# A change to a kernel

A Trainium2 kernel in raw Bass. Each change is traced through the code before it is run; then its result is given, and at the end why.

## The inputs

From the reference program:

~~~python
D_MODEL = 1024
BATCH = 1
SEQ = 256
DEPTH = 1
CHUNK = 64
N_META = 16
Q_BLOCK = 128
ROPE_THETA = 10000.0
NORM_EPS = 1e-6
NEG_INF = -1e30
FOX_HEADS = 8
FOX_HEAD_DIM = 64
DSA_HEADS = 8
Q_RANK = 256
KV_RANK = 128
QK_NOPE_DIM = 64
QK_ROPE_DIM = 32
V_HEAD_DIM = 64
IDX_HEADS = 4
IDX_HEAD_DIM = 64
IDX_ROPE_DIM = 32
IDX_TOPK_MAX = 256
N_EXPERTS = 32
TOP_K = 4
D_EXPERT = D_MODEL
SWIGLU_ALPHA = 1.702
SWIGLU_LIMIT = 7.0
EXPERT_BLOCK = 128
FOX_WIDTH = FOX_HEADS * FOX_HEAD_DIM
DSA_WIDTH = DSA_HEADS * V_HEAD_DIM
IN_SPLITS = (FOX_WIDTH, FOX_WIDTH, FOX_WIDTH, FOX_HEADS, Q_RANK, KV_RANK, QK_ROPE_DIM, IDX_HEAD_DIM, IDX_HEADS, D_MODEL, D_MODEL)
D_IN = sum(IN_SPLITS)
kernel_name = 'hybrid_fox_dsa_moe_meta_layer'
_drawn_inputs = setup_inputs
def setup_inputs(seed: int = 0) -> dict:
    key = jax.random.key(seed)
    ks = jax.random.split(key, 24)
    f32 = jnp.float32
    L = DEPTH
    def nrm(k, shape, scale):
        return jax.random.normal(k, shape, f32) * scale
    def gain(k, shape):
        return 1.0 + 0.02 * jax.random.normal(k, shape, f32)
    return {
        'x': nrm(ks[0], (BATCH, SEQ, D_MODEL), 1.0),
        'meta_tokens': nrm(ks[1], (N_META, D_MODEL), 1.0),
        'norm_mix_g': gain(ks[2], (L, D_MODEL)),
        'w_in': nrm(ks[3], (L, D_MODEL, D_IN), D_MODEL ** -0.5),
        'b_forget': nrm(ks[4], (L, FOX_HEADS), 0.1),
        'q_norm_g': gain(ks[5], (L, Q_RANK)),
        'w_uq': nrm(ks[6], (L, Q_RANK, DSA_HEADS * (QK_NOPE_DIM + QK_ROPE_DIM)), Q_RANK ** -0.5),
        'kv_norm_g': gain(ks[7], (L, KV_RANK)),
        'w_uk': nrm(ks[8], (L, DSA_HEADS, QK_NOPE_DIM, KV_RANK), KV_RANK ** -0.5),
        'w_uv': nrm(ks[9], (L, DSA_HEADS, KV_RANK, V_HEAD_DIM), KV_RANK ** -0.5),
        'w_qidx': nrm(ks[10], (L, Q_RANK, IDX_HEADS * IDX_HEAD_DIM), Q_RANK ** -0.5),
        'kidx_ln_g': gain(ks[11], (L, IDX_HEAD_DIM)),
        'kidx_ln_b': nrm(ks[12], (L, IDX_HEAD_DIM), 0.02),
        'w_branch_a': nrm(ks[13], (L, FOX_WIDTH, D_MODEL), FOX_WIDTH ** -0.5),
        'w_branch_b': nrm(ks[14], (L, DSA_WIDTH, D_MODEL), DSA_WIDTH ** -0.5),
        'w_out': nrm(ks[15], (L, D_MODEL, D_MODEL), D_MODEL ** -0.5),
        'norm_ffn_g': gain(ks[16], (L, D_MODEL)),
        'w_router': nrm(ks[17], (L, D_MODEL, N_EXPERTS), D_MODEL ** -0.5),
        'b_router': nrm(ks[18], (L, N_EXPERTS), 0.01),
        'w_gate_up': nrm(ks[19], (L, N_EXPERTS, D_MODEL, 2 * D_EXPERT), D_MODEL ** -0.5),
        'b_gate_up': nrm(ks[20], (L, N_EXPERTS, 2 * D_EXPERT), 0.01),
        'w_down': nrm(ks[21], (L, N_EXPERTS, D_EXPERT, D_MODEL), D_EXPERT ** -0.5),
        'b_down': nrm(ks[22], (L, N_EXPERTS, D_MODEL), 0.01),
        'norm_final_g': gain(ks[23], (D_MODEL,)),
    }
def setup_inputs(seed=0):
    import zlib
    import numpy as np
    out = dict(_drawn_inputs(seed))
    spreads = {}
    factors = {'kv_norm_g': 3.241, 'b_gate_up': 8.0, 'b_down': 8.0, 'norm_final_g': 2.904}
    for name, (base, spread) in spreads.items():
        noise = np.random.default_rng([zlib.crc32(name.encode()), seed]).standard_normal(out[name].shape)
        drawn = base * np.exp(spread * noise) if base else spread * noise
        out[name] = jnp.asarray(drawn.astype(out[name].dtype))
    for name, factor in factors.items():
        out[name] = (out[name] * factor).astype(out[name].dtype)
    return out
~~~

## The kernel

This version passes the check below. Parts that the changes do not touch are left out, as marked.

~~~python
import concourse.bass as bass
from concourse import mybir
from contextlib import ExitStack
P = 128
D = 1024
SEQ = 256
META = 16
KEYS = META + SEQ
CH = D // P
HEADS = 8
HD = 64
NOPE, ROPE = 64, 32
QK = NOPE + ROPE
QRANK, KVRANK = 256, 128
IH, ID = 4, 64
TOPK_SEL = 64
EXPERTS, TOPK = 32, 4
ARENA = 31800
CAP = 64
PAIRS = EXPERTS // 2
RCOLS = EXPERTS + 2
# ... lines 22 to 26 left out
MID = 8 + QRANK + KVRANK + ROPE + ID + IH
# ... lines 28 to 31 left out
TILES = [(P, META), (P, META + P), (META, 0)]
WIDTH = [META + P, META + 2 * P]
K_ID, K_LT, K_ONE, K_FM, K_CM, K_IOTA, K_COS, K_SIN = 0, 128, 256, 384, 656, 928, 992, 1040
K_THR = 1088
KCOLS = 1092
SLOT = 2048
NSLOT = 8
MIX_LOADS = 24
GU_ROWS = 4
DN_ROWS = 2 * GU_ROWS
EWIDTH = GU_ROWS * 2 * D
ESLOT = 2 * NSLOT * SLOT // EWIDTH
GU_LOADS = CH // GU_ROWS
EXPERT_LOADS = GU_LOADS + 1
PASS_LOADS = EXPERTS * EXPERT_LOADS
PASS_USES = PASS_LOADS // ESLOT
QUARTERS = 4
QWIDTH = EWIDTH // QUARTERS
UNROLL = 2
TURN_LOADS = 2 * UNROLL * EXPERT_LOADS
# ... lines 52 to 58 stand in the diff
V_MIX, V_FFN, V_Q, V_KV, V_ROWS = 0, 8, 16, 18, 19
LATENT = 32
def mixer_jobs():
# ... lines 62 to 93 left out
def build(nc, x, meta, w_in, b_forget, w_uq, w_uk, w_uv, w_qidx, kln_g, kln_b, w_a, w_b, w_out,
# ... lines 95 to 97 left out
    ALU, ACT, AX = mybir.AluOpType, mybir.ActivationFunctionType, mybir.AxisListType
# ... lines 99 to 102 left out
    with ctx:
        def sb(name, cols, dt=f32):
            return ctx.enter_context(nc.sbuf_tensor(name, [P, cols], dt))
        def sem(name):
            return ctx.enter_context(nc.semaphore(name))
        ring = sb("ring", NSLOT * SLOT)
        kst = sb("kst", KCOLS)
        h1 = sb("h1", 2 * D)
        vraw = sb("vraw", P)
        vT = sb("vT", V_ROWS)
        biasT = sb("biasT", 16 * EXPERTS)
        wr = sb("wr", CH * EXPERTS)
        bfor = sb("bfor", HEADS)
        klng = sb("klng", ID)
        klnb = sb("klnb", ID)
# ... lines 118 to 124 stand in the diff
        npi = sb("npi", 1, i32)
        arena = sb("arena", ARENA)
        at = [0]
        def take(n):
            at[0] += n
            assert at[0] <= ARENA, at[0]
            return arena[:, at[0] - n:at[0]]
# ... lines 132 to 150 left out
        at[0] = tail = max(at[0], 15 * D)
# ... lines 152 to 182 left out
        at[0] = 0
        hs = take(2 * D).rearrange("p (t n) -> p t n", t=2)
        gl = take(2 * D)
        hT = gl.rearrange("p (c k) -> p c k", c=CH)
        fin = gl.rearrange("p (t n) -> p t n", t=2)
# ... lines 188 to 193 stand in the diff
        pickg = take(4 * P).rearrange("p (e t j) -> p e t j", e=2, t=2)
        gz = take(2 * EXPERTS).rearrange("p (t e) -> p t e", t=2)
        assert at[0] <= freed
        at[0] = freed
        bdn = take(D)[0:EXPERTS, :]
        yr = take(512)
        pickgT = take(2 * P)
        gT = take(2 * P)[0:EXPERTS, :]
        kept = take(KEPT * D)
        assert at[0] <= tail
        ident = kst[:, K_ID:K_ID + P]
# ... lines 205 to 212 left out
        psum = ctx.enter_context(nc.psum_tensor("psum", [P, 8 * 512], f32))
        bank = [psum[:, n * 512:(n + 1) * 512] for n in range(8)]
        def banks(a, b):
            return psum[:, a * 512:b * 512]
# ... lines 217 to 228 left out
        slot_loaded = [sem(f"slot{n}_loaded") for n in range(NSLOT)]
        wide_loaded = [sem(f"wide_slot{n}_loaded") for n in range(ESLOT)]
        wide_used = [sem(f"wide_slot{n}_used") for n in range(ESLOT)]
# ... lines 232 to 238 stand in the diff
        s_ss = sem("x_squares_summed")
        s_ms = sem("x_mean_square_ready")
        s_sd = sem("x_deviation_ready")
# ... lines 242 to 269 left out
        s_rkt = sem("rank_table_ready")
        s_rmx = sem("router_maximum_ready")
        s_rex = sem("router_exp_ready")
# ... lines 273 to 282 stand in the diff
        s_pick = sem("pick_ready")
        s_pkg = sem("gated_picks_ready")
        s_gath = sem("pair_gathered")
        s_xg = sem("gathered_in_sbuf")
        s_pgf = sem("gated_pick_transposed")
        s_pgt = sem("gated_pick_in_sbuf")
        s_glu = sem("glu_clamped")
        s_lin = sem("linear_part_out_of_psum")
        s_sig = sem("sigmoid_ready")
        s_act = sem("activation_ready")
        s_y = sem("down_rows_in_sbuf")
        s_sc = sem("rows_scattered")
        s_acc = [sem(f"rows_of_tile{t}_added") for t in range(2)]
# ... lines 296 to 302 stand in the diff
        s_moe = sem("vector_expert_step")
        block = ctx.enter_context(nc.Block())
        def job_bank(name):
            return bank[JOB[name] % ROT]
# ... lines 307 to 310 left out
        def fill_end(last, name):
            last.then_inc(filled[JOB[name] % ROT], 1)
        def wait_filled(eng, name):
            eng.wait_ge(filled[JOB[name] % ROT], JOB[name] // ROT + 1)
        def empty_end(last, name):
            last.then_inc(emptied[JOB[name] % ROT], 1)
        def wait_emptied(eng, name):
            eng.wait_ge(emptied[JOB[name] % ROT], JOB[name] // ROT + 1)
        def slot_done(eng, tb, o):
            idx = GU_LOADS + o
            eng.wait_ge(wide_used[idx % ESLOT], tb * (QUARTERS * TURN_USES) + QUARTERS * (idx // ESLOT + 1))
# ... lines 322 to 327 left out
        def eslot(k):
            home, n = divmod(k % ESLOT, ESLOT // 2)
            return (ring if home else more)[:, n * EWIDTH:(n + 1) * EWIDTH]
# ... lines 331 to 344 left out
        def _(sp):
            sp.dma_start(h1[:, 0:D], x[0, 0:P, :]).then_inc(s_x[0], 16)
            sp.dma_start(kst[:, 0:P], consts[:, 0:P]).then_inc(s_idn, 16)
            in_cols(sp, 0, C_MID, MID // 2)
            sp.dma_start(h1[:, D:2 * D], x[0, P:2 * P, :]).then_inc(s_x[1], 16)
# ... lines 350 to 367 left out
            def gate_up_rows(e, part):
                r = part * GU_ROWS * P
                return w_gu[0, cols(e, 1), r:r + GU_ROWS * P, :].rearrange("e (p j) n -> p (e j n)", j=GU_ROWS)
            def down_rows(e):
                return w_dn[0, cols(e, 1), :, :].rearrange("e (p j) n -> p (e j n)", j=DN_ROWS)
# ... lines 373 to 407 stand in the diff
                    if job is None:
                        sp.wait_ge(s_half, 1)
                    else:
                        wait_filled(sp, job)
            def last_slot_ahead():
                half = EWIDTH // 2
                rows = gate_up_rows(1, 1)
                sp.dma_start(eslot(3)[:, 0:half], rows[:, 0:half]).then_inc(s_ahead, 16)
                return lambda: sp.dma_start(eslot(3)[:, half:EWIDTH], rows[:, half:EWIDTH]).then_inc(wide_loaded[3], 16)
            sp.wait_ge(s_pv, len(ITEMS) // 2)
            for idx in range(2):
                sp.dma_start(eslot(idx), gate_up_rows(0, idx)).then_inc(wide_loaded[idx], 16)
            mixer_slots_free(0, 4)
            sp.dma_start(eslot(2), gate_up_rows(1, 0)).then_inc(wide_loaded[2], 16)
            sp.wait_ge(s_mg, 4)
            sp.dma_start(kept, down_rows(EXPERTS - 1)[:, EWIDTH // 2:EWIDTH]).then_inc(s_kept, 16)
            mixer_slots_free(4, 6)
# ... lines 425 to 434 stand in the diff
                with sp.Fori(1, n_pass) as b:
                    for idx in range(ESLOT):
                        sp.wait_ge(wide_used[idx], b * (QUARTERS * PASS_USES))
                        if idx < 3:
                            sp.dma_start(eslot(idx), gate_up_rows(idx // 2, idx % 2)).then_inc(wide_loaded[idx], 16)
# ... lines 440 to 450 stand in the diff
            nc.gpsimd.memset(st[:], 1.0).then_inc(s_clear, 1)
            nc.gpsimd.memset(mid[:, 2, :], 0.0).then_inc(s_clear, 1)
            vector_rows(pool, q_norm_g, LATENT, 2, s_vec2)
            vector_rows(pool, kv_norm_g, LATENT + V_KV - V_Q, 1, s_vec2)
            pool.wait_ge(slot_loaded[1], 16)
            for dst, src in ((bfor, b_forget), (klng, kln_g), (klnb, kln_b), (brt, b_router)):
                pool.dma_start(dst[:], src.broadcast_to([P, dst.shape[1]])).then_inc(s_late, 16)
# ... lines 458 to 464 left out
            pool.dma_start(wr[:].rearrange("p (b n) -> p b n", b=GU_LOADS),
                           w_router[0].rearrange("(b p j) e -> p b (j e)", p=P, j=GU_ROWS)).then_inc(s_wr, 16)
# ... lines 467 to 474 left out
        def _(sc):
            vector_rows(sc, norm_mix_g, V_MIX, CH, s_vec)
            sc.dma_start(gain,
                         norm_ffn_g.rearrange("a (c n) -> (a c) n", c=GU_LOADS)).then_inc(s_vec, 16)
            sc.wait_ge(s_clear, 1)
            sc.activation(st[:, 60:61], st[:, 61:62], ACT.Sqrt)
            for t, (rows, _) in enumerate(TILES):
                sc.wait_ge(s_x[t], 16)
                src = h1[:, t * D:(t + 1) * D] if t < 2 else xs[0:META, 2 * D:3 * D]
                sc.activation(qtok[0:rows, 0, :], src, ACT.Square, accum_out=st[0:rows, t:t + 1]).then_inc(s_ss, 1)
# ... lines 485 to 536 left out
            for n in range(2 * IH):
# ... lines 538 to 542 left out
                ins = sc.activation(rel[:, n % 3, 0:WIDTH[t]], job_bank(name)[:, 0:WIDTH[t]], ACT.Relu,
                                    scale=IH ** -0.5 * ID ** -0.5)
# ... lines 545 to 576 left out
            for t in range(2):
# ... lines 578 to 584 left out
                sc.activation(hs[:, t, :].rearrange("q (b j p) -> q b j p", p=P, j=GU_ROWS),
                              h1[:, t * D:(t + 1) * D].rearrange("q (b p j) -> q b j p", p=P, j=GU_ROWS),
                              ACT.Copy, scale=st[:, 22 + t:23 + t]).then_inc(s_hs, 1)
            sc.dma_start(bdn, b_dn[0]).then_inc(s_bdn, 16)
            sc.dma_start(gfin, norm_final_g.rearrange("(a n) -> a n", a=1).broadcast_to([P, D])).then_inc(s_gfin, 16)
            for t in range(2):
                sc.wait_ge(s_rmx, t + 1)
                sc.activation(rk[:, 64 + 32 * t:96 + 32 * t], rk[:, 32 * t:32 * t + 32], ACT.Exp,
                              bias=st[:, 24 + t:25 + t]).then_inc(s_rex, 1)
            sc.wait_ge(s_btf, 1)
# ... lines 595 to 637 stand in the diff
                tb = sc.snap(b * TURNS + (TURNS - 1))
                expert_pair(tb, 0, False)
# ... lines 640 to 650 stand in the diff
            chain = [0]
            def link(ins):
                chain[0] += 1
                ins.then_inc(s_dch, 1)
                dve.wait_ge(s_dch, chain[0])
            def scaled(dst, src, vec, cols):
                return v.tensor_tensor(dst, src, vec.unsqueeze(2).broadcast_to([P] + cols), ALU.mult)
# ... lines 658 to 665 left out
            def input_scale(t):
                rows = TILES[t][0]
                dve.wait_ge(s_ss, t + 1)
                v.tensor_scalar(st[:, 3 + t:4 + t], st[:, t:t + 1], 1.0 / D, EPS, ALU.mult, ALU.add).then_inc(s_ms, 1)
# ... lines 670 to 672 left out
                v.tensor_scalar(xs[0:rows, t * D:(t + 1) * D], src, st[0:rows, 3 + t:4 + t], None,
                                ALU.mult).then_inc(s_xs, 1)
            def input_features(t):
                rows, col = TILES[t]
# ... lines 677 to 734 left out
            for n, o in enumerate((0, ID)):
                last = rope4(kk[:, :, o:o + 16], kk[:, :, o + 16:o + 32], kk[:, :, o:o + 16],
# ... lines 737 to 765 left out
            for n in range(2 * IH):
# ... lines 767 to 769 left out
                base = cmask[:, KEYS - w:KEYS] if h == 0 else isc[:, t, 0:w]
# ... lines 771 to 783 left out
            for i in range(len(ITEMS) + 2):
                if i < len(ITEMS):
# ... lines 786 to 788 left out
                    scale = (QK if b else HD) ** -0.5
# ... lines 790 to 833 left out
            gt3 = gates[:].rearrange("p (t e) -> p t e", t=2)
# ... lines 835 to 841 left out
            def gathered(n):
                for k in range(2):
                    dve.wait_ge(s_gath, n * 2 + (k + 1))
                    scaled(xg[:, 4 * k:4 * k + 4, :], bank[k].rearrange("p (c j) -> p c j", c=4),
                           vT[:, V_FFN + 4 * k:V_FFN + 4 * k + 4], [4, P]).then_inc(s_xg, 1)
            lg = rk[:, 0:64].rearrange("p (t e) -> p t e", t=2)
            ex = rk[:, 64:128]
            wk = rk[:, 128:192]
            msk = rk[:, 192:256]
# ... lines 851 to 868 left out
            def choose(t):
# ... lines 870 to 874 left out
                v.tensor_scalar(st[:, 24 + t:25 + t], m8[:, 0:1], -1.0, None, ALU.mult).then_inc(s_rmx, 1)
# ... lines 876 to 880 left out
            def rank_tile(t):
                dve.wait_ge(s_rank, t + 1)
                v.scalar_tensor_tensor(rk3[:, t, 0:EXPERTS], bank[7][:, 64 + 32 * t:96 + 32 * t], RANK0,
                                       msk[:, 32 * t:32 * t + 32], ALU.add, ALU.mult).then_inc(s_rkt, 1)
                dve.wait_ge(s_rkt, t + 1)
                pick_tile(t, slice(0, 2)).then_inc(s_pick0, 1)
# ... lines 887 to 899 left out
            rank_tile(1)
            link(v.tensor_reduce(st[:, 48:49], bank[7][:, 128:160], AX.X, ALU.max))
# ... lines 902 to 925 stand in the diff
                    step[0] += 1
                    ins.then_inc(s_moe, 1)
                    dve.wait_ge(s_moe, first + step[0])
                return mlink
            def picks(mlink, g, pair):
                for e in range(2):
                    for t in range(2):
                        ins = v.tensor_tensor(pickg[:, e, t, :].rearrange("p (d j) -> p d j", d=2),
                                              pick[:, t, e * CAP:(e + 1) * CAP].unsqueeze(1).broadcast_to([P, 2, CAP]),
                                              gt3[:, t, cols(pair + e, 1)].unsqueeze(2).broadcast_to([P, 2, CAP]),
                                              ALU.mult)
                ins.then_inc(s_pkg, 1)
                dve.wait_ge(s_pkg, g + 1)
# ... lines 939 to 945 stand in the diff
                dve.wait_ge(s_tf, x + 1)
                mlink(with_bias(glu, rows[:, :, 0:CAP], 0))
                v.tensor_scalar(glu, glu, 7.0, None, ALU.min).then_inc(s_glu, 1)
                with_bias(lin, rows[:, :, CAP:2 * CAP], 8).then_inc(s_lin, 1)
                dve.wait_ge(s_lin, x + 1)
                mlink(v.tensor_scalar(lin, lin, 7.0, -7.0, ALU.min, ALU.max))
            def activated(mlink, x):
# ... lines 953 to 1015 stand in the diff
            tr = nc.tensor.transpose
            def loaded(n):
                pe.wait_ge(slot_loaded[n % NSLOT], 16 * (n // NSLOT + 1))
            def used(last, n):
                last.then_inc(wide_used[n % ESLOT], 1)
# ... lines 1021 to 1044 left out
            half = MID // 2
            def mid_block(t, s):
                rows, col = TILES[t]
# ... lines 1048 to 1149 left out
            def fox_values(t):
                name = ("va", t)
                rows, col = TILES[t]
# ... lines 1153 to 1305 left out
            def gather(k):
                for c in range(4):
                    for t in range(2):
                        ins = mm(bank[k][:, c * P:(c + 1) * P], hs[:, t, (4 * k + c) * P:(4 * k + c + 1) * P],
                                 pick[:, t, :], start=t == 0, stop=t == 1)
                ins.then_inc(s_gath, 1)
# ... lines 1312 to 1352 left out
            pe.wait_ge(s_pick0, 1)
# ... lines 1354 to 1361 left out
            mm(rb[:, 128:160], ones, mk[1], start=False, stop=True).then_inc(s_rank, 1)
            bias_features(8).then_inc(s_btf, 1)
            pe.wait_ge(s_pick0, 2)
# ... lines 1365 to 1367 left out
            n_pass = pe.value_load(npi[0:1, 0:1], min_val=1, max_val=SEQ // CAP)
            gather_first(1, 1)
            for n in range(2, ROT):
                wait_emptied(pe, last_jobs[n])
# ... lines 1372 to 1428 stand in the diff
                for t in range(2):
                    for n in range(2):
# ... lines 1431 to 1497 stand in the diff
def _constants(np):
    k = np.zeros((P, KCOLS), np.float32)
# ... lines 1500 to 1507 left out
    half = ROPE // 2
    inv = (np.float32(10000.0) ** (-np.arange(half, dtype=np.float32) / np.float32(half))).astype(np.float32)
    for t, (rows, col) in enumerate(TILES):
# ... lines 1511 to 1536 left out
~~~

## The check

Each version is built for the chip and then run in the instruction-level simulator with its race detector on. The run must end, and the outputs must be finite and agree with the reference within bounds. A version can fail by a data race, a semaphore race, a deadlock, NaN or inf, wrong values, a read of memory that it has not written, or a refusal by the build. The simulator fills memory that was never written with NaN and refuses most reads of bytes that still belong to an earlier tile.

## Change 1, to the kernel above

~~~diff
--- before.py
+++ after.py
@@ -52,7 +52,9 @@
 TURN_USES = TURN_LOADS // ESLOT
 TURNS = PAIRS // UNROLL
 KEPT = D // 2 // P
-PASS_ADDS = EXPERTS + 1
+REFILL_END = 3 * ESLOT
+LOAD_TURNS = (PASS_LOADS - ESLOT - REFILL_END) // TURN_LOADS
+BIAS_TURN = 3
 LAST_READ = [("mid", 2)] * 2 + [("ka", 1), ("ka", 3), ("qa", 1), ("qa", 3)] + [("va", 2)] * 2 \
     + [("gate", 2 * m + 1) for m in range(8)] + [("ba", 3)] * 2 + [("bb", 3)] * 2 \
     + [None] * 2 + [("out", 1, 1)] * 2
@@ -118,7 +120,7 @@
         brt = sb("brt", EXPERTS)
         st = sb("st", 64)
         rk = sb("rk", 8 * EXPERTS)
-        gates = sb("gates", 2 * RCOLS)
+        gates = sb("gates", 2 * EXPERTS)
         rank = sb("rank", 2 * RCOLS)
         top8 = sb("top8", 16)
         npf = sb("npf", 4)
@@ -188,6 +190,7 @@
         gl = gl[:, 0:D]
         xg = take(CH * P).rearrange("p (c j) -> p c j", c=CH)
         braw = arena[0:EXPERTS, at[0]:at[0] + 2 * D]
+        spare = arena[:, at[0]:at[0] + D]
         glu, lin, sg, act = [take(512) for _ in range(4)]
         gfin = take(D)
         pick = take(2 * P).rearrange("p (t j) -> p t j", t=2)
@@ -232,7 +235,8 @@
         part_loaded = [sem(f"first_quarters_of_slot{n}_loaded") for n in range(ESLOT)]
         s_kept = sem("kept_down_rows_loaded")
         s_ahead = sem("first_half_of_last_slot_loaded")
-        s_end = sem("first_quarter_of_last_down_rows_loaded")
+        end_loaded = [[sem(f"quarter{q}_of_slot{n}_loaded_for_last_expert") for q in range(QUARTERS - 1)]
+                      for n in range(ESLOT)]
         filled = [sem(f"bank{n}_filled") for n in range(ROT)]
         emptied = [sem(f"bank{n}_emptied") for n in range(ROT)]
         s_clear = sem("pool_cleared")
@@ -273,10 +277,10 @@
         s_mask = sem("router_mask_ready")
         s_np = sem("pass_count_ready")
         s_bdn = sem("down_biases_loaded")
-        s_gz = sem("gates_ready")
         s_gzf = sem("gates_transposed")
         s_gT = sem("gates_by_expert_in_sbuf")
         s_bm = sem("gated_down_biases_ready")
+        s_ba = [sem(f"down_biases_of_tile{t}_added") for t in range(2)]
         s_gl = sem("gate_up_rows_in_sbuf")
         s_tf = sem("gate_up_transposed")
         s_pick0 = sem("first_pick_ready")
@@ -296,7 +300,10 @@
         s_fss = sem("final_squares_summed")
         s_fms = sem("final_mean_square_ready")
         s_fsd = sem("final_deviation_ready")
-        s_fin = sem("output_rows_ready")
+        s_fri = sem("final_scale_ready")
+        s_fg = sem("rows_of_tile1_times_gain")
+        s_fin = sem("output_rows_of_tile0_ready")
+        s_fin1 = sem("output_rows_of_tile1_ready")
         s_out = sem("output_stored")
         s_dch = sem("vector_step")
         s_ach = sem("scalar_step")
@@ -373,35 +380,44 @@
             def rows_of(idx_less, e0):
                 m, part = divmod(idx_less, EXPERT_LOADS)
                 return gate_up_rows(e0 + m, part) if part < GU_LOADS else down_rows(e0 + m - 1)
-            def quarter_of(idx, rows, q):
+            def quarter_of(idx, rows, q, arrived):
                 part = slice(q * QWIDTH, (q + 1) * QWIDTH)
-                arrived = part_loaded[idx % ESLOT] if q < QUARTERS - 1 else wide_loaded[idx % ESLOT]
                 sp.dma_start(eslot(idx)[:, part], rows[:, part]).then_inc(arrived, 16)
-            def first_refill(tb):
-                for idx in range(ESLOT, 2 * ESLOT):
+            def slot_free(idx, base):
+                sp.wait_ge(wide_used[idx % ESLOT], base + QUARTERS * (idx // ESLOT))
+            def first_refill(base):
+                for idx in range(ESLOT, REFILL_END):
                     for q in range(QUARTERS):
-                        sp.wait_ge(wide_used[idx % ESLOT], tb * (QUARTERS * TURN_USES) + q + 1)
-                        quarter_of(idx, rows_of(idx - GU_LOADS, 1), q)
-            def turn_of_loads(tb, j):
-                for o in range(TURN_LOADS):
-                    sp.wait_ge(wide_used[o % ESLOT],
-                               tb * (QUARTERS * TURN_USES) + QUARTERS * (2 + o // ESLOT))
-                    sp.dma_start(eslot(o), rows_of(o, j * (2 * UNROLL) + 3)).then_inc(wide_loaded[o % ESLOT], 16)
-            def last_loads(tb):
-                for o in range(ESLOT):
-                    sp.wait_ge(wide_used[o], tb * (QUARTERS * TURN_USES) + QUARTERS * 2)
-                    if o < ESLOT - 1:
-                        sp.dma_start(eslot(o), rows_of(o, EXPERTS - 1)).then_inc(wide_loaded[o], 16)
+                        sp.wait_ge(wide_used[idx % ESLOT], base + QUARTERS * (idx // ESLOT - 1) + q + 1)
+                        quarter_of(idx, rows_of(idx - GU_LOADS, 1), q,
+                                   wide_loaded[idx % ESLOT] if q == QUARTERS - 1 else part_loaded[idx % ESLOT])
+            def whole_load(idx, base, e0):
+                slot_free(idx, base)
+                sp.dma_start(eslot(idx), rows_of(idx - GU_LOADS, e0)).then_inc(wide_loaded[idx % ESLOT], 16)
+            def last_loads(base):
+                for idx in range(PASS_LOADS - ESLOT, PASS_LOADS):
+                    if idx == PASS_LOADS - ESLOT:
+                        whole_load(idx, base, 1)
                         continue
-                    rows = down_rows(EXPERTS - 1)
-                    for q in range(2):
-                        part = slice(q * QWIDTH, (q + 1) * QWIDTH)
-                        sp.dma_start(eslot(o)[:, part], rows[:, part]).then_inc(wide_loaded[o] if q else s_end, 16)
+                    slot_free(idx, base)
+                    rows = rows_of(idx - GU_LOADS, 1) if idx < PASS_LOADS - 1 else down_rows(EXPERTS - 1)
+                    parts = QUARTERS if idx < PASS_LOADS - 1 else QUARTERS // 2
+                    for q in range(parts):
+                        quarter_of(idx, rows, q, wide_loaded[idx % ESLOT] if q == parts - 1 else end_loaded[idx % ESLOT][q])
             def whole_pass(b):
-                first_refill(sp.snap(b * TURNS))
-                with sp.Fori(0, TURNS - 1) as j:
-                    turn_of_loads(sp.snap(b * TURNS + j), j)
-                last_loads(sp.snap(b * TURNS + (TURNS - 1)))
+                base = b * (QUARTERS * PASS_USES)
+                if not isinstance(b, int):
+                    base = sp.snap(base)
+                first_refill(base)
+                with sp.Fori(0, LOAD_TURNS) as j:
+                    turn = j * (QUARTERS * TURN_USES) + base
+                    if not isinstance(b, int):
+                        turn = sp.snap(turn)
+                    for o in range(TURN_LOADS):
+                        whole_load(REFILL_END + o, turn, j * (2 * UNROLL) + 1)
+                for idx in range(REFILL_END + LOAD_TURNS * TURN_LOADS, PASS_LOADS - ESLOT):
+                    whole_load(idx, base, 1)
+                last_loads(base)
             def mixer_slots_free(first, last):
                 for n in range(first, last):
                     job = LAST_READ[MIX_LOADS - NSLOT + n]
@@ -425,10 +441,7 @@
             second_half = last_slot_ahead()
             mixer_slots_free(6, 8)
             second_half()
-            first_refill(0)
-            with sp.Fori(0, TURNS - 1) as j:
-                turn_of_loads(j, j)
-            last_loads(TURNS - 1)
+            whole_pass(0)
             sp.wait_ge(s_np, 1)
             n_pass = sp.value_load(npi[0:1, 0:1], min_val=1, max_val=SEQ // CAP)
             with sp.If(n_pass > 1):
@@ -440,11 +453,10 @@
                         else:
                             last_slot_ahead()()
                     whole_pass(b)
-            for t in range(2):
-                for n in range(2):
-                    sp.wait_ge(s_fin, 2 * t + n + 1)
-                    col = slice(n * 512, (n + 1) * 512)
-                    sp.dma_start(out[0, t * P:(t + 1) * P, col], fin[:, t, col]).then_inc(s_out, 16)
+            for n in range(2):
+                sp.wait_ge(s_fin, n + 1)
+                col = slice(n * 512, (n + 1) * 512)
+                sp.dma_start(out[0, 0:P, col], fin[:, 0, col]).then_inc(s_out, 16)
             sp.wait_ge(s_out, 64)
         @block.gpsimd
         def _(pool):
@@ -595,43 +607,43 @@
             sc.activation(biasT[:], job_bank(("out", 1, 0)), ACT.Copy).then_inc(s_bT, 1)
             sc.wait_ge(s_np, 1)
             n_pass = sc.value_load(npi[0:1, 0:1], min_val=1, max_val=SEQ // CAP)
-            def rows_out(tb, o, x):
+            def rows_out(tb, o, home):
                 slot_done(sc, tb, o)
                 sc.activation(gl.rearrange("q (b j p) -> q b j p", p=P, j=DN_ROWS),
-                              banks(2, 4).rearrange("q (b p j) -> q b j p", p=P, j=DN_ROWS),
+                              banks(home, home + 2).rearrange("q (b p j) -> q b j p", p=P, j=DN_ROWS),
                               ACT.Copy).then_inc(s_gl, 1)
             def sigmoid(x):
                 sc.wait_ge(s_glu, x + 1)
                 sc.activation(sg, glu, ACT.Sigmoid, scale=1.702).then_inc(s_sig, 1)
-            def pick_out(x):
+            def pick_out(x, home):
                 sc.wait_ge(s_pgf, x + 1)
-                sc.activation(pickgT, bank[7][:, 0:2 * P], ACT.Copy).then_inc(s_pgt, 1)
+                sc.activation(pickgT, bank[home][:, 0:2 * P], ACT.Copy).then_inc(s_pgt, 1)
             def down_out(tb, o):
                 slot_done(sc, tb, o)
                 sc.activation(yr, bank[1], ACT.Copy).then_inc(s_y, 1)
             def expert_pair(tb, u, last):
                 a = tb * (2 * UNROLL) + 2 * u
                 o = 2 * EXPERT_LOADS * u
-                rows_out(tb, o + 1, a + 1)
-                pick_out(a)
+                sigmoid(a)
+                rows_out(tb, o + 1, 2)
+                pick_out(a, 7)
+                if last:
+                    sigmoid(a + 1)
                 down_out(tb, o + 2)
-                sigmoid(a + 1)
                 if not last:
-                    rows_out(tb, o + 4, a + 2)
-                pick_out(a + 1)
+                    sigmoid(a + 1)
+                    rows_out(tb, o + 4, 2)
+                pick_out(a + 1, 0 if last else 7)
                 down_out(tb, o + 3 if last else o + 5)
-                if not last:
-                    sigmoid(a + 2)
             with sc.Fori(0, n_pass) as b:
-                tb = sc.snap(b * TURNS)
-                slot_done(sc, tb, -1)
-                sc.activation(gl.rearrange("q (b j p) -> q b j p", p=P, j=DN_ROWS),
-                              banks(2, 4).rearrange("q (b p j) -> q b j p", p=P, j=DN_ROWS),
-                              ACT.Copy).then_inc(s_gl, 1)
+                rows_out(sc.snap(b * TURNS), -1, 6)
+                with sc.Fori(0, BIAS_TURN) as j:
+                    tb = sc.snap(b * TURNS + j)
+                    for u in range(UNROLL):
+                        expert_pair(tb, u, False)
                 sc.wait_ge(s_gzf, b + 1)
-                sc.activation(gT, bank[0][0:EXPERTS, 0:2 * P], ACT.Copy).then_inc(s_gT, 1)
-                sigmoid(tb * (2 * UNROLL))
-                with sc.Fori(0, TURNS - 1) as j:
+                sc.activation(gT, bank[1][0:EXPERTS, 0:2 * P], ACT.Copy).then_inc(s_gT, 1)
+                with sc.Fori(BIAS_TURN, TURNS - 1) as j:
                     tb = sc.snap(b * TURNS + j)
                     for u in range(UNROLL):
                         expert_pair(tb, u, False)
@@ -640,11 +652,19 @@
                 expert_pair(tb, 1, True)
             sc.activation(st[:, 60:61], st[:, 61:62], ACT.Sqrt)
             for t in range(2):
-                sc.wait_ge(s_acc[t], n_pass * PASS_ADDS)
-                sc.activation(hs[:, t, :], h1[:, t * D:(t + 1) * D], ACT.Square,
+                sc.wait_ge(s_acc[t], n_pass * EXPERTS)
+                sc.activation(spare, h1[:, t * D:(t + 1) * D], ACT.Square,
                               accum_out=st[:, 28 + t:29 + t]).then_inc(s_fss, 1)
+                sc.wait_ge(s_fss, t + 1)
             sc.wait_ge(s_fms, 1)
             sc.activation(st[:, 30:32], st[:, 30:32], ACT.Sqrt).then_inc(s_fsd, 1)
+            sc.wait_ge(s_fri, 1)
+            sc.wait_ge(s_fg, 1)
+            for n in range(2):
+                col = slice(n * 512, (n + 1) * 512)
+                sc.activation(fin[:, 1, col], fin[:, 1, col], ACT.Copy, scale=st[:, 31:32]).then_inc(s_fin1, 1)
+                sc.wait_ge(s_fin1, n + 1)
+                sc.dma_start(out[0, P:2 * P, col], fin[:, 1, col]).then_inc(s_out, 16)
         @block.vector
         def _(dve):
             v = nc.vector
@@ -902,24 +922,22 @@
             link(v.tensor_tensor(st[:, 52:56], thr, st[:, 48:49].broadcast_to([P, SEQ // CAP]), ALU.is_lt))
             link(v.tensor_reduce(st[:, 49:50], st[:, 52:56], AX.X, ALU.add))
             v.tensor_copy(npi[:], st[:, 49:50]).then_inc(s_np, 1)
-            gathered(0)
-            dve.wait_ge(s_rex, 2)
-            link(v.tensor_tensor(ex, ex, msk, ALU.mult))
-            link(v.tensor_reduce(st[:, 26:28], ex.rearrange("p (t e) -> p t e", t=2), AX.X, ALU.add))
-            link(v.reciprocal(st[:, 26:28], st[:, 26:28]))
-            link(v.tensor_tensor(gt3[:, :, 0:EXPERTS], ex.rearrange("p (t e) -> p t e", t=2),
-                                 st[:, 26:28].unsqueeze(2).broadcast_to([P, 2, EXPERTS]), ALU.mult))
-            dve.wait_ge(s_pick0, 2)
-            v.tensor_copy(gz, gt3[:, :, 0:EXPERTS]).then_inc(s_gz, 1)
-            link(v.tensor_copy(gt3[:, :, EXPERTS:RCOLS], gt3[:, :, 0:2]))
             link(v.tensor_scalar(rk3[:, :, EXPERTS:RCOLS], rk3[:, :, 0:2], -float(CAP), None, ALU.add))
             dve.wait_ge(s_np, 1)
             n_pass = dve.value_load(npi[0:1, 0:1], min_val=1, max_val=SEQ // CAP)
             dve.wait_ge(s_bT, 1)
             bias = biasT[:].rearrange("p (m e) -> p m e", e=EXPERTS)
-            STEPS = 3
+            STEPS, GATE_STEPS = 3, 4
             TURN_STEPS = 2 * UNROLL * STEPS
-            PASS_STEPS = EXPERTS * STEPS + 1
+            PASS_STEPS = GATE_STEPS + EXPERTS * STEPS + 1
+            def gate_weights(mlink):
+                dve.wait_ge(s_rex, 2)
+                mlink(v.tensor_tensor(ex, ex, msk, ALU.mult))
+                mlink(v.tensor_reduce(st[:, 26:28], ex.rearrange("p (t e) -> p t e", t=2), AX.X, ALU.add))
+                mlink(v.reciprocal(st[:, 26:28], st[:, 26:28]))
+                mlink(v.tensor_tensor(gt3, ex.rearrange("p (t e) -> p t e", t=2),
+                                      st[:, 26:28].unsqueeze(2).broadcast_to([P, 2, EXPERTS]), ALU.mult))
+                v.tensor_scalar(gz, gt3, st[:, 50:51], None, ALU.mult)
             def expert_steps(first):
                 step = [0]
                 def mlink(ins):
@@ -939,7 +957,7 @@
                 pick_pair(cols(pair + 2, 2)).then_inc(s_pick, 1)
                 dve.wait_ge(s_pick, g + 1)
             def clamped(mlink, x, e):
-                rows = banks(2, 4).rearrange("p (m j) -> p m j", m=8)
+                rows = banks(4, 6).rearrange("p (m j) -> p m j", m=8)
                 def with_bias(dst, src, m):
                     return v.tensor_tensor(dst.rearrange("p (m j) -> p m j", m=8), src,
                                            bias[:, m:m + 8, cols(e, 1)].broadcast_to([P, 8, CAP]), ALU.add)
@@ -953,63 +971,68 @@
                 dve.wait_ge(s_sig, x + 1)
                 mlink(v.scalar_tensor_tensor(lin, lin, 1.0, glu, ALU.add, ALU.mult))
                 v.tensor_tensor(act, lin, sg, ALU.mult).then_inc(s_act, 1)
-            def add_rows(x, adds):
+            def add_rows(x):
                 for t in range(2):
                     dve.wait_ge(s_sc, x * 2 + (t + 1))
                     half = h1[:, t * D:(t + 1) * D]
                     v.tensor_tensor(half, half, banks(4 + 2 * t, 6 + 2 * t), ALU.add).then_inc(s_acc[t], 1)
                 for t in range(2):
-                    dve.wait_ge(s_acc[t], adds + 1)
-            def expert_pair(mlink, tb, u, j, adds, last):
+                    dve.wait_ge(s_acc[t], x + 1)
+            def expert_pair(mlink, tb, u, j, last):
                 g = tb * UNROLL + u
                 x = tb * (2 * UNROLL) + 2 * u
                 pair = j * (2 * UNROLL) + 2 * u
                 picks(mlink, g, pair)
-                clamped(mlink, x + 1, pair + 1)
-                add_rows(x, adds + (2 * u + 1))
-                gathered(g + 1)
-                activated(mlink, x + 1)
+                clamped(mlink, x, pair)
+                activated(mlink, x)
+                if last:
+                    clamped(mlink, x + 1, pair + 1)
+                    slot_done(dve, tb, 2 * EXPERT_LOADS * u + 2)
+                    activated(mlink, x + 1)
+                add_rows(x)
                 if not last:
-                    clamped(mlink, x + 2, pair + 2)
-                add_rows(x + 1, adds + (2 * u + 2))
-                if not last:
-                    activated(mlink, x + 2)
+                    gathered(g + 1)
+                    clamped(mlink, x + 1, pair + 1)
+                    activated(mlink, x + 1)
+                add_rows(x + 1)
             with dve.Fori(0, n_pass) as b:
-                x = dve.snap(b * EXPERTS)
+                gathered(b * PAIRS)
                 mlink = expert_steps(dve.snap(b * PASS_STEPS))
-                clamped(mlink, x, 0)
+                gate_weights(mlink)
+                with dve.Fori(0, BIAS_TURN) as j:
+                    tb = dve.snap(b * TURNS + j)
+                    mlink = expert_steps(dve.snap(b * PASS_STEPS + j * TURN_STEPS + GATE_STEPS))
+                    for u in range(UNROLL):
+                        expert_pair(mlink, tb, u, j, False)
                 for t in range(2):
                     dve.wait_ge(s_bm, b * 2 + (t + 1))
                     half = h1[:, t * D:(t + 1) * D]
-                    v.tensor_tensor(half, half, banks(4 + 2 * t, 6 + 2 * t), ALU.add).then_inc(s_acc[t], 1)
-                v.memset(gz, 0.0)
+                    v.tensor_tensor(half, half, banks(4 + 2 * t, 6 + 2 * t), ALU.add).then_inc(s_ba[t], 1)
                 for t in range(2):
-                    dve.wait_ge(s_acc[t], b * PASS_ADDS + 1)
-                activated(mlink, x)
-                with dve.Fori(0, TURNS - 1) as j:
+                    dve.wait_ge(s_ba[t], b + 1)
+                v.memset(st[:, 50:51], 0.0)
+                with dve.Fori(BIAS_TURN, TURNS - 1) as j:
                     tb = dve.snap(b * TURNS + j)
-                    adds = dve.snap(b * PASS_ADDS + j * (2 * UNROLL))
-                    mlink = expert_steps(dve.snap(b * PASS_STEPS + j * TURN_STEPS + STEPS))
+                    mlink = expert_steps(dve.snap(b * PASS_STEPS + j * TURN_STEPS + GATE_STEPS))
                     for u in range(UNROLL):
-                        expert_pair(mlink, tb, u, j, adds, False)
+                        expert_pair(mlink, tb, u, j, False)
                 j = TURNS - 1
                 tb = dve.snap(b * TURNS + j)
-                adds = dve.snap(b * PASS_ADDS + j * (2 * UNROLL))
-                mlink = expert_steps(dve.snap(b * PASS_STEPS + (j * TURN_STEPS + STEPS)))
-                expert_pair(mlink, tb, 0, j, adds, False)
-                expert_pair(mlink, tb, 1, j, adds, True)
+                mlink = expert_steps(dve.snap(b * PASS_STEPS + j * TURN_STEPS + GATE_STEPS))
+                expert_pair(mlink, tb, 0, j, False)
+                expert_pair(mlink, tb, 1, j, True)
                 mlink(v.tensor_scalar(rank[:], rank[:], -float(CAP), None, ALU.add))
             dve.wait_ge(s_gfin, 16)
+            v.tensor_tensor(fin[:, 1, :], h1[:, D:2 * D], gfin, ALU.mult).then_inc(s_fg, 1)
             dve.wait_ge(s_fss, 2)
             v.tensor_scalar(st[:, 30:32], st[:, 28:30], 1.0 / D, EPS, ALU.mult, ALU.add).then_inc(s_fms, 1)
             dve.wait_ge(s_fsd, 1)
-            link(v.reciprocal(st[:, 30:32], st[:, 30:32]))
-            for t in range(2):
-                for n in range(2):
-                    col = slice(n * 512, (n + 1) * 512)
-                    v.scalar_tensor_tensor(fin[:, t, col], h1[:, t * D + n * 512:t * D + (n + 1) * 512],
-                                           st[:, 30 + t:31 + t], gfin[:, col], ALU.mult,
-                                           ALU.mult).then_inc(s_fin, 1)
+            v.reciprocal(st[:, 30:32], st[:, 30:32]).then_inc(s_fri, 1)
+            dve.wait_ge(s_fri, 1)
+            for n in range(2):
+                col = slice(n * 512, (n + 1) * 512)
+                v.scalar_tensor_tensor(fin[:, 0, col], h1[:, n * 512:(n + 1) * 512], st[:, 30:31], gfin[:, col],
+                                       ALU.mult, ALU.mult).then_inc(s_fin, 1)
         @block.tensor
         def _(pe):
             mm = nc.tensor.matmul
@@ -1372,57 +1395,48 @@
             def features(x):
                 pe.wait_ge(s_gl, x + 1)
                 for m in range(CH):
-                    ins = tr(bank[2 + m // 4][:, (m % 4) * P:(m % 4 + 1) * P], gl[:, m * P:(m + 1) * P], ident)
+                    ins = tr(bank[4 + m // 4][:, (m % 4) * P:(m % 4 + 1) * P], gl[:, m * P:(m + 1) * P], ident)
                 ins.then_inc(s_tf, 1)
-            def arrived(tb, o, parts):
+            def arrived(tb, o):
                 idx = GU_LOADS + o
                 pe.wait_ge(wide_loaded[idx % ESLOT], tb * (16 * TURN_USES) + 16 * (idx // ESLOT + 1))
-                if parts is not None:
-                    pe.wait_ge(part_loaded[idx % ESLOT], parts)
-            def gate_up(tb, o, e, fresh, parts):
+                if ESLOT <= idx < REFILL_END and parts[0] is not None:
+                    pe.wait_ge(part_loaded[idx % ESLOT], parts[0] + 48 * (idx // ESLOT))
+            def gate_up(tb, o, e, home, fresh, between):
                 for c in range(CH):
                     k, j = divmod(c, GU_ROWS)
                     if c % 4 == 0 and fresh is not None:
                         pe.wait_ge(s_xg, fresh + (c // 4 + 1))
                     if j == 0:
-                        arrived(tb, o + k, parts)
+                        arrived(tb, o + k)
                         if o + k == GU_LOADS - 1 and e == 1:
                             pe.wait_ge(s_ahead, ahead[0])
                     idx = GU_LOADS + o + k
                     for n in range(2):
                         for h in range(2):
-                            ins = mm(bank[2 + n][h * CAP:(h + 1) * CAP, :], xg[:, c, e * CAP:(e + 1) * CAP],
+                            ins = mm(bank[home + n][h * CAP:(h + 1) * CAP, :], xg[:, c, e * CAP:(e + 1) * CAP],
                                      eslot(idx)[:, (2 * j + h) * D + n * 512:(2 * j + h) * D + (n + 1) * 512],
                                      start=c == 0, stop=c == CH - 1)
                     used(ins, idx)
-            def pick_rows(x, e):
+                    if c == 3 and between is not None:
+                        between()
+            def pick_rows(x, e, home=7):
                 for t in range(2):
-                    ins = tr(bank[7][:, t * P:(t + 1) * P], pickg[:, e, t, :], ident)
+                    ins = tr(bank[home][:, t * P:(t + 1) * P], pickg[:, e, t, :], ident)
                 ins.then_inc(s_pgf, 1)
             def down_chunk(c, w, first, last):
                 for n in range(2):
                     ins = mm(bank[1][n * CAP:(n + 1) * CAP, :], act[:, c * CAP:(c + 1) * CAP],
                              w[:, n * 512:(n + 1) * 512], start=first, stop=last)
                 return ins
-            def down(tb, o, x, parts):
+            def down(tb, o, x):
                 pe.wait_ge(s_act, x + 1)
-                arrived(tb, o, parts)
+                arrived(tb, o)
                 idx = GU_LOADS + o
                 for c in range(CH):
                     ins = down_chunk(c, eslot(idx)[:, c * D:(c + 1) * D], c == 0, c == CH - 1)
                     if c % 2 == 1:
                         used(ins, idx)
-            def last_down(tb, o, x, ended):
-                pe.wait_ge(s_act, x + 1)
-                pe.wait_ge(s_kept, 16)
-                idx = GU_LOADS + o
-                for c in range(KEPT, CH):
-                    down_chunk(c, kept[:, (c - KEPT) * D:(c - KEPT + 1) * D], c == KEPT, False)
-                pe.wait_ge(s_end, ended)
-                for c in range(KEPT):
-                    if c == 2:
-                        arrived(tb, o, None)
-                    used(down_chunk(c, eslot(idx)[:, c * D:(c + 1) * D], False, c == KEPT - 1), idx)
             def scatter(x):
                 pe.wait_ge(s_pgt, x + 1)
                 pe.wait_ge(s_y, x + 1)
@@ -1431,67 +1445,119 @@
                         ins = mm(bank[4 + 2 * t + n], pickgT[n * CAP:(n + 1) * CAP, t * P:(t + 1) * P],
                                  yr[n * CAP:(n + 1) * CAP, :], start=True, stop=True)
                     ins.then_inc(s_sc, 1)
-            ahead = [None]
-            def expert_pair(tb, u, adds, parts, last):
+            ahead, parts = [None], [None]
+            def expert_pair(tb, u):
                 g = tb * UNROLL + u
                 x = tb * (2 * UNROLL) + 2 * u
                 o = 2 * EXPERT_LOADS * u
-                parts = parts if u == 0 and not last else None
-                pe.wait_ge(s_lin, x + 1)
-                gate_up(tb, o, 1, None, None)
-                pe.wait_ge(s_pkg, g + 1)
-                for t in range(2):
-                    pe.wait_ge(s_acc[t], adds + (2 * u + 1))
+                def first_features():
+                    pe.wait_ge(s_pkg, g + 1)
+                    features(x)
+                def second_features():
+                    pe.wait_ge(s_acc[0], x + 1)
+                    features(x + 1)
+                gate_up(tb, o, 1, 2, None, first_features)
                 pick_rows(x, 0)
-                down(tb, o + 2, x, parts)
-                features(x + 1)
+                down(tb, o + 2, x)
                 scatter(x)
                 pe.wait_ge(s_pick, g + 1)
                 gather(0)
                 gather(1)
-                if not last:
-                    pe.wait_ge(s_lin, x + 2)
-                    gate_up(tb, o + 3, 0, g * 2 + 2, parts)
+                gate_up(tb, o + 3, 0, 2, g * 2 + 2, second_features)
                 for t in range(2):
-                    pe.wait_ge(s_acc[t], adds + (2 * u + 2))
+                    pe.wait_ge(s_acc[t], x + 1)
                 pick_rows(x + 1, 1)
-                if last:
-                    last_down(tb, o + 3, x + 1, parts_end[0])
-                else:
-                    down(tb, o + 5, x + 1, parts)
-                    features(x + 2)
+                down(tb, o + 5, x + 1)
                 scatter(x + 1)
-            parts_end = [None]
+            def end_quarter(idx, q, b):
+                n = idx % ESLOT
+                parts = QUARTERS if n < ESLOT - 1 else QUARTERS // 2
+                if q < parts - 1:
+                    pe.wait_ge(end_loaded[n][q], b * 16 + 16)
+                elif q == parts - 1:
+                    pe.wait_ge(wide_loaded[n], b * (16 * PASS_USES) + 16 * PASS_USES)
+            def last_pair(tb, b):
+                u = UNROLL - 1
+                g = tb * UNROLL + u
+                x = tb * (2 * UNROLL) + 2 * u
+                first = PASS_LOADS - ESLOT
+                pe.wait_ge(wide_loaded[0], b * (16 * PASS_USES) + 16 * PASS_USES)
+                for c in range(CH):
+                    k, j = divmod(c, GU_ROWS)
+                    idx = first + k
+                    if k == 1:
+                        end_quarter(idx, j, b)
+                    for n in range(2):
+                        for h in range(2):
+                            ins = mm(bank[2 + n][h * CAP:(h + 1) * CAP, :], xg[:, c, CAP:2 * CAP],
+                                     eslot(idx)[:, (2 * j + h) * D + n * 512:(2 * j + h) * D + (n + 1) * 512],
+                                     start=c == 0, stop=c == CH - 1)
+                    used(ins, idx)
+                    if c == 3:
+                        pe.wait_ge(s_pkg, g + 1)
+                        features(x)
+                pick_rows(x, 0)
+                pe.wait_ge(s_act, x + 1)
+                features(x + 1)
+                idx = first + 2
+                for c in range(CH):
+                    if c % 2 == 0:
+                        end_quarter(idx, c // 2, b)
+                    ins = down_chunk(c, eslot(idx)[:, c * D:(c + 1) * D], c == 0, c == CH - 1)
+                    if c % 2 == 1:
+                        used(ins, idx)
+                pe.wait_ge(s_lin, x + 2)
+                scatter(x)
+                pick_rows(x + 1, 1, 0)
+                pe.wait_ge(s_kept, 16)
+                pe.wait_ge(s_act, x + 2)
+                idx = first + 3
+                for c in range(KEPT, CH):
+                    down_chunk(c, kept[:, (c - KEPT) * D:(c - KEPT + 1) * D], c == KEPT, False)
+                for c in range(KEPT):
+                    if c % 2 == 0:
+                        end_quarter(idx, c // 2, b)
+                    used(down_chunk(c, eslot(idx)[:, c * D:(c + 1) * D], False, c == KEPT - 1), idx)
+                for t in range(2):
+                    pe.wait_ge(s_acc[t], x + 1)
+                scatter(x + 1)
+                pe.wait_ge(s_pick, g + 1)
+                gather(0)
+                gather(1)
             pe.wait_ge(s_bT, 1)
             with pe.Fori(0, n_pass) as b:
-                tb = pe.snap(b * TURNS)
                 x = pe.snap(b * EXPERTS)
-                ahead[0] = parts_end[0] = pe.snap(b * 16 + 16)
-                parts = pe.snap(b * 48 + 48)
-                gate_up(tb, -GU_LOADS, 0, x, None)
-                pe.wait_ge(s_gz, 1)
+                ahead[0] = pe.snap(b * 16 + 16)
+                fine = pe.snap(b * (48 * (REFILL_END // ESLOT - 1)))
+                gate_up(pe.snap(b * TURNS), -GU_LOADS, 0, 6, x, None)
+                parts[0] = fine
+                with pe.Fori(0, BIAS_TURN) as j:
+                    tb = pe.snap(b * TURNS + j)
+                    for u in range(UNROLL):
+                        expert_pair(tb, u)
+                parts[0] = None
                 for t in range(2):
-                    ins = tr(bank[0][0:EXPERTS, t * P:(t + 1) * P], gz[:, t, :], ident)
+                    ins = tr(bank[1][0:EXPERTS, t * P:(t + 1) * P], gz[:, t, :], ident)
                 ins.then_inc(s_gzf, 1)
-                features(x)
                 pe.wait_ge(s_bdn, 16)
+                for t in range(2):
+                    pe.wait_ge(s_acc[t], x + 4 * BIAS_TURN)
                 pe.wait_ge(s_gT, b + 1)
                 for t in range(2):
                     for n in range(2):
                         ins = mm(bank[4 + 2 * t + n], gT[:, t * P:(t + 1) * P], bdn[:, n * 512:(n + 1) * 512],
                                  start=True, stop=True)
                     ins.then_inc(s_bm, 1)
-                with pe.Fori(0, TURNS - 1) as j:
+                with pe.Fori(BIAS_TURN, TURNS - 1) as j:
                     tb = pe.snap(b * TURNS + j)
-                    adds = pe.snap(b * PASS_ADDS + j * (2 * UNROLL))
                     for u in range(UNROLL):
-                        expert_pair(tb, u, adds, parts, False)
+                        expert_pair(tb, u)
                 tb = pe.snap(b * TURNS + (TURNS - 1))
-                adds = pe.snap(b * PASS_ADDS + (TURNS - 1) * (2 * UNROLL))
-                expert_pair(tb, 0, adds, None, False)
-                expert_pair(tb, 1, adds, None, True)
+                expert_pair(tb, 0)
+                last_pair(tb, b)
                 for t in range(2):
-                    pe.wait_ge(s_acc[t], adds + (2 * UNROLL + 1))
+                    pe.wait_ge(s_acc[t], x + EXPERTS)
+                    pe.wait_ge(s_ba[t], b + 1)
 _INS = ['x', 'meta_tokens', 'w_in', 'b_forget', 'w_uq', 'w_uk', 'w_uv', 'w_qidx', 'kidx_ln_g', 'kidx_ln_b',
         'w_branch_a', 'w_branch_b', 'w_out', 'norm_mix_g', 'norm_ffn_g', 'q_norm_g', 'kv_norm_g',
         'w_router', 'b_router', 'w_gate_up', 'b_gate_up', 'w_down', 'b_down', 'norm_final_g']
~~~

### Trace

1. Hunks in order.
- Constants: `PASS_ADDS` goes; `REFILL_END`=12, `LOAD_TURNS`=(96-4-12)//12=6, `BIAS_TURN`=3.
- `gates` shrinks to 64 columns; `spare` aliases the first D columns after `xg`, which are `glu` and `lin`.
- Semaphores: `s_end` becomes `end_loaded[n][q]`; `s_gz` goes; `s_ba`, `s_fri`, `s_fg`, `s_fin1` arrive.
- SP: more quartered refill, looped whole loads, quartered final loads; tile 0 stores only.
- Scalar: new pair order, `gT` from bank 1, squares into `spare`, tile 1 scaled and stored here.
- Vector: gates computed inside the pass, `clamped` reads banks 4 and 5, new pair order, new tail.
- Tensor: `features` into banks 4 and 5, called inside `gate_up`; first gate_up in banks 6 and 7; bias after turn 2; new `last_pair`.

2. Load order. EWIDTH=8192, ESLOT=4, TURN_LOADS=12, TURN_USES=3, PASS_USES=24. `rows_of(idx-2,1)`: idx 4 gives (0,2), down 0; idx 5 gives gate_up(2,0); 7 gives down 1; 12 gives (3,1), gate_up(4,1). PE uses o=9, k=1 of turn 0, index 12, for expert 4: agreement. The loop covers 12..83, the Python loop 84..91, `last_loads` 92..95. Index 93 is gate_up(31,1), 94 is down(30), and 95 is replaced by down(31). All match `last_pair`.

3. Slot reuse. Refill idx 4 q waits for used[0] ≥ q+1; idx 8 q for ≥ 4+q+1. Each gate_up chunk is one quarter and increments; each down quarter is two chunks and increments at odd c. Whole idx 12 waits for 12, after 0, 4 and 8; at j=5, o=11, idx 23 waits 60+20=80, absolute idx 83, 83//4·4=80. Idx 92 waits 92. SP order equals PE use order, so no wait cycle arises there.

4. Can a PE wait on quarters be met early? `part_loaded` gets 48 per refill, 96 per slot per pass; `arrived` asks `parts[0] + 48 * (idx // ESLOT)`, so 48 then 96, with `fine`=96b. Idx 8's first quarter starts only after a use of idx 4, which follows its wait, so it cannot supply the 48. On turns 1 and 2 the waits are already met, and `wide_loaded` ≥ tb·48+16(idx//4+1) governs whole loads. `end_loaded` has one DMA per pass each; slot 3 uses q0 and `wide_loaded[3]`, matching `parts`=2. Chunks 4..7 come from `kept`.

5. Banks 2 and 3. `gate_up` with home 2 overwrites them at c=0, before `features` waits on `s_gl`. Has Scalar read them? Scalar runs `rows_out` before `pick_out`, and the preceding PE `scatter` waits on that `s_pgt`; ScalarE is FIFO. So the read is over, for both halves of the pair.

6. Banks 4 and 5. First features wait on `s_pkg` g+1; Vector's `picks` follow `add_rows(x-1)`, or the bias addition at g=6, with their waits. The second wait is `s_acc[0]` x+1, the exact reader of 4 and 5. Scatter(x) follows `s_act` x+1, after both `clamped` reads. In `last_pair`, features(x+1) follows `s_act` x+1, and scatter(x) has `s_lin` x+2.

7. Banks 6 and 7. The first gate_up waits on `s_xg` x+1; on pass 0 that follows Vector's rank reads of bank 7, and the mixer's banks are covered by the `wait_emptied` loop as far as printed (ROT is left out). `pick_rows(x)` into 7 comes after `s_gl`, hence after `rows_out(...,6)`. `pick_rows(x+1)` waits both `s_acc`. In the last pair it goes to bank 0, whose gather was read before `s_xg` of pair 15.

8. Bank 1. Bias transposes follow scatter(11), which waited `s_y`; `s_gT` holds PE until Scalar has copied. Gathers after the last scatter follow `s_y` x+2 and `s_pgt` x+2. Nothing collides.

9. Is `gl` overwritten while PE transposes it? `rows_out(o+1)` waits for all four uses of the second half, issued after the c==3 features; matmuls complete in order on TensorE per the Trainium skill's TensorE page. The start `rows_out` adds one, and the counts give 1+31=32 per pass, which agrees with x+1.

10. `act`, `yr`, `pickgT`. Normal pairs run `add_rows` between activations. The last pair has `slot_done(dve, tb, 2 * EXPERT_LOADS * u + 2)`: o=8, idx 10, used[2] ≥ 84+12=96, the end of down idx 94. `down_out(o+3)` waits used[3] ≥ 96, after scatter(x) in PE order. `pick_out(a+1)` waits `s_pgf`, also after scatter(x).

11. Gather counts. Two before the loop and two per pair, so pass b starts with 32b+2; `gathered(b*PAIRS)` wants that. Fifteen later calls make `s_xg` 32 per pass. Mid-pair `fresh`=2g+2 wants 2g+4, supplied by `gathered(g+1)`.

12. Removed `dve.wait_ge(s_pick0, 2)`: does Vector now read `pick` unordered, the DRAIN being no fence on the VectorE page? PE gathers after `pe.wait_ge(s_pick0, 2)`, and `gathered` waits for `s_gath` 2 before `picks`. The chain holds transitively.

13. `gz` is written with no increment. Later Vector increments are waited for by PE over three turns, and the engine is FIFO. Its multiplier `st[:, 50:51]` starts as 1.0 from the pool memset and becomes 0 after the bias addition, so pass 2 adds no bias. Other printed uses take columns 48, 49 and 52:56; omitted lines may use 50, which cannot be seen. On pass 2, ex·msk is unchanged, so the gates repeat.

14. Vector steps: 4 gate links, 3 per expert, 1 at the end: 101. Last turn starts at 84+4=88, adds 12 to reach 100, and rank takes 101. `gt3` is [P,2,32]; `picks` index at most 31; the two extra rank columns stay in `rk3`.

15. Deadlock test, ordinary pair: PE c0..3, then features; Vector clamps; Scalar sigmoid, then `rows_out` after c7; Vector activates; PE down; Scalar copies; PE scatters and gathers; Vector adds, then gathers; PE gate_up, features, and so on. Last pair: features(x+1) needs activated(x); Scalar's sigmoid(a+1) precedes `down_out`, and Vector clamps x+1 without waiting for scatter. `slot_done` needs only down(x). Scatter(x+1) waits `s_acc` x+1, given after activated(x+1). No cycle.

16. Bias: PE waits `s_acc` x+12, after experts 0..11; Vector waits `s_ba` before the next additions, and PE's next write to these banks waits on a later `s_pkg`.

17. Tail. `spare` overlaps `glu`/`lin`, dead after the last `s_acc`; the still-running gather reads `hs`, which is no longer overwritten. `fin[:,1]` is written after h1's additions, and Scalar waits `s_fg` and `s_fri` before its in-place Copy, then waits `s_fin1` before each DMA. Tile 0's two stores and tile 1's two make `s_out` 64, and 64 is the only wait on it. A [P,1] scale on an ACTIVATE is legal per the ScalarE page.

18. Semaphores grow by about 15 net; the full list is left out, so the total cannot be held against the limit.

19. No fault found. The riskiest new access is the last pair's features(x+1) into banks 4 and 5 ahead of scatter(x); `pe.wait_ge(s_act, x + 1)` and `pe.wait_ge(s_lin, x + 2)` close it. The residue is unseen: column 50, ROT and the semaphore total. Forecast: the version should pass.

Verdict before the run: it passes the check (chance of passing: 82 in 100).

### Result

The version passed the check.

## Why change 1 passed

A near version failed with a semaphore race:

~~~text
SemaphoreRace: PE (I-4834) waits for semaphore $137 first_quarters_of_slot1_loaded_for_last_expert >= 16, which can be met by SP (I-298) (incremented it to 16) and also by SP (I-300) (incremented it to 48): on hardware the wait may pass after either.
~~~

From that version to this one:

~~~diff
--- before.py
+++ after.py
@@ -236,5 +236,6 @@
         s_kept = sem("kept_down_rows_loaded")
         s_ahead = sem("first_half_of_last_slot_loaded")
-        end_loaded = [sem(f"first_quarters_of_slot{n}_loaded_for_last_expert") for n in range(ESLOT)]
+        end_loaded = [[sem(f"quarter{q}_of_slot{n}_loaded_for_last_expert") for q in range(QUARTERS - 1)]
+                      for n in range(ESLOT)]
         filled = [sem(f"bank{n}_filled") for n in range(ROT)]
         emptied = [sem(f"bank{n}_emptied") for n in range(ROT)]
@@ -403,5 +404,5 @@
                     parts = QUARTERS if idx < PASS_LOADS - 1 else QUARTERS // 2
                     for q in range(parts):
-                        quarter_of(idx, rows, q, wide_loaded[idx % ESLOT] if q == parts - 1 else end_loaded[idx % ESLOT])
+                        quarter_of(idx, rows, q, wide_loaded[idx % ESLOT] if q == parts - 1 else end_loaded[idx % ESLOT][q])
             def whole_pass(b):
                 base = b * (QUARTERS * PASS_USES)
@@ -927,5 +928,5 @@
             dve.wait_ge(s_bT, 1)
             bias = biasT[:].rearrange("p (m e) -> p m e", e=EXPERTS)
-            STEPS, GATE_STEPS = 3, 5
+            STEPS, GATE_STEPS = 3, 4
             TURN_STEPS = 2 * UNROLL * STEPS
             PASS_STEPS = GATE_STEPS + EXPERTS * STEPS + 1
@@ -937,5 +938,5 @@
                 mlink(v.tensor_tensor(gt3, ex.rearrange("p (t e) -> p t e", t=2),
                                       st[:, 26:28].unsqueeze(2).broadcast_to([P, 2, EXPERTS]), ALU.mult))
-                mlink(v.tensor_scalar(gz, gt3, st[:, 50:51], None, ALU.mult))
+                v.tensor_scalar(gz, gt3, st[:, 50:51], None, ALU.mult)
             def expert_steps(first):
                 step = [0]
@@ -1473,5 +1474,5 @@
                 parts = QUARTERS if n < ESLOT - 1 else QUARTERS // 2
                 if q < parts - 1:
-                    pe.wait_ge(end_loaded[n], b * (16 * (parts - 1)) + 16 * (q + 1))
+                    pe.wait_ge(end_loaded[n][q], b * 16 + 16)
                 elif q == parts - 1:
                     pe.wait_ge(wide_loaded[n], b * (16 * PASS_USES) + 16 * PASS_USES)
@@ -1506,4 +1507,5 @@
                     if c % 2 == 1:
                         used(ins, idx)
+                pe.wait_ge(s_lin, x + 2)
                 scatter(x)
                 pick_rows(x + 1, 1, 0)
~~~

The easiest place to break was the final quartered loads. SP issues quarters of one slot back to back, and PE consumes each as soon as it arrives.

In the near version the three early quarters of slot 1 all incremented `end_loaded[idx % ESLOT]`, 16 each, while PE waited for `b * (16 * (parts - 1)) + 16 * (q + 1)`. For q=0 on pass 0 that is 16. The message says I-298 brings the semaphore to 16 and I-300 to 48, and that the wait for 16 may pass after either. So it did not name one quarter.

The Trainium skill's DMA page gives the same rule: DMAs in flight that share a semaphore can fill a partial count between them.

The passing version increments `end_loaded[idx % ESLOT][q]`, at most one DMA per semaphore per pass, and waits `pe.wait_ge(end_loaded[n][q], b * 16 + 16)`. The last quarter uses `wide_loaded`.

`part_loaded` still takes three quarters on one semaphore. Its wait asks for all 48, then 96, and the second refill's first quarter starts only after a use of the first, so no partial count is awaited.

The added `pe.wait_ge(s_lin, x + 2)` keeps scatter(x) off banks 4 and 5 until Vector has read them. The message does not exercise it; no run of a version without that line alone is shown.

On a chip. No chip run of this version is shown, and a pass in the simulator leaves that open.

The trace in hindsight. The forecast was right. Step 4 decided it: it asked whether a quarter wait can be met early and closed it by the separate semaphores. Step 6 also found the `s_lin` wait.

One overstatement: step 4's "`end_loaded` has one DMA per pass each". Of the 12 semaphores, 7 get one: three for slot 1, three for slot 2, one for slot 3. Slot 0's three and slot 3's other two get none, and PE waits on none of those five.

Two smaller slips change nothing. Step 3's "increments at odd c" does not hold for index 95, whose four chunks in `last_pair` each increment; the total is still four per load. Step 13's list of other printed columns of `st` is short: the printed code also uses 0 to 5, 22 to 31, 60 and 61, none of them column 50.

Steps 7 (ROT), 11 and 12 (the initial gathers), 13 (column 50) and 18 (the semaphore total) lean on left-out lines. The pass settles the build's semaphore total and, for these inputs in the simulator, the other doubts.

To carry over. When a load is split into pieces that are awaited one by one, check that each piece awaited alone has its own semaphore, or that the wait asks for the sum of all pieces in flight on it, or that every increment the wait does not count is ordered after the wait or after the increments it counts.
